# Hybrid network forward pass with attention, convolution and gated recurrence blocks

A Trainium2 kernel in Tile, and a series of changes to it. Each change is traced through the code, then its result is given.

The kernel streams weights in half-chunks through `rawp`, splits each into a high and a low part, and forms each product of these weights from three matmuls that accumulate in a PSUM bank, mostly of `pacc`. `Prog.run` walks the chunks: it prepares halves ahead, runs `c.mm`, flushes the pending evacuations of the chunk before, and lets generator tasks such as attention, convolution and statistics emit their instructions in between. The residual stream stays in SBUF as `X`, sixteen tiles of 128 features, with tokens along the free dimension. `boundary` gathers sums and sums of squares of new residual tiles into `sumd` and `ssum`, and matmuls with `ones` turn them into per-token statistics. Tile derives the semaphores and slot releases from the tile accesses, while `tc.manual_schedule()` leaves the instruction order to the code.

## The inputs

The reference program's inputs, by name, type and shape:

~~~text
x: float32 [1, 256, 2048]
a_norm: float32 [1, 2048]
a_w_in: float32 [1, 2048, 16384]
a_rel_bias: float32 [1, 32, 513]
a_w_out: float32 [1, 4096, 2048]
kv_norm: float32 [2048]
kv_w: float32 [2048, 8192]
f_w: float32 [2048, 32]
f_b: float32 [32]
b_norm: float32 [1, 2048]
b_w_in: float32 [1, 2048, 8192]
b_w_out: float32 [1, 4096, 2048]
final_norm: float32 [2048]
meta_tokens_2: float32 [16, 2048]
ln_in_g_2: float32 [2048]
ln_in_b_2: float32 [2048]
w_in_2: float32 [2, 2048, 5120]
conv_dw_w_2: float32 [2, 31, 512]
conv_dw_b_2: float32 [2, 512]
conv_ln_g_2: float32 [2, 512]
conv_ln_b_2: float32 [2, 512]
conv_pw_w_2: float32 [2, 512, 512]
conv_pw_b_2: float32 [2, 512]
attn_sinks_2: float32 [2, 16]
lru_conv_w_2: float32 [2, 4, 512]
lru_conv_b_2: float32 [2, 512]
lru_wa_2: float32 [2, 8, 64, 64]
lru_ba_2: float32 [2, 512]
lru_wx_2: float32 [2, 8, 64, 64]
lru_bx_2: float32 [2, 512]
lru_lambda_2: float32 [2, 512]
w_out_2: float32 [2, 2048, 2048]
ln_post_g_2: float32 [2, 2048]
ln_post_b_2: float32 [2, 2048]
~~~

## The kernel

This version passes the check below. Parts that the changes do not touch are left out, as marked.

~~~python
import math
from contextlib import ExitStack
import numpy as np
import concourse.bass as bass
import concourse.tile as tile
from concourse import mybir
from concourse._compat import with_exitstack
F32 = mybir.dt.float32
F32R = mybir.dt.float32r
AF = mybir.ActivationFunctionType
ALU = mybir.AluOpType
AX = mybir.AxisListType
PSUM = bass.MemoryType.PSUM
DRAM = bass.MemoryType.DRAM
P = 128
S = 256
NM = 16
L = S + NM
LW = L + 2
HS = 8 * LW
NFIRST = 16
NI = 3
FIN = [(0, 2), (2, 4), (6, 2), (8, 4), (12, 2), (14, 2)]
TAB = 2 * L + 128 + 416 + 16
FILL = 2500.0
MID = 4
SQB = 3
BACK = 4000.0
KT = 16
DM = 2048
DI = 4096
NH = 32
SC_A = 128.0 ** -0.5
SC_2 = 64.0 ** -0.5
NEG = -1.0e30
LOOK = 3
RAWB = 5
ALPHA = 4.0 ** 0.25
N_CONV = 31
BACC = {"dynamic_dma_scratch_size": 1024}
_W = [("a_norm", 16), ("kv_norm", 16), ("b_norm", 16), ("final", 16), ("lng", 16), ("lnb", 16)]
# ... lines 42 to 45 left out
COL = {}
# ... lines 47 to 50 left out
NP_ = _n
class Estimate:
    SETS = {"Exp": "e", "Ln": "e", "Silu": "s", "Sigmoid": "g", "Sqrt": "q", "Tanh": "e"}
# ... lines 54 to 137 left out
class Pool:
    def __init__(self, est, pool, bufs=1):
        self.est, self.pool, self.bufs = est, pool, bufs
    def tile(self, shape, dtype, tag=None, name=None, **k):
        t = self.pool.tile(shape, dtype, **({"tag": tag} if tag else {}), name=name, **k)
        self.est.alloc((id(self), tag or name), k.get("bufs", self.bufs), t)
        return t
class Chunk:
    def __init__(self, mm, begin=None, evac=None, spawn=(), need=(), after=()):
        self.mm, self.begin, self.evac = mm, begin, evac
        self.spawn, self.need, self.after = spawn, need, after
class Prog:
# ... lines 150 to 155 left out
    def add(self, c):
        self.chunks.append(c)
    def load(self, i):
# ... lines 159 to 161 left out
        t = self.raw.tile([P, 1024], F32, tag="raw", name=f"raw{i}")
        self.nc.sync.dma_start(out=t, in_=self.ws[ci][:, 1024 * h:1024 * h + 1024])
        self.rawt[i] = t
    def ahead(self, i):
        while self.loaded <= i:
            self.load(self.loaded)
            self.loaded += 1
    def high(self, i):
        if i < 2 * len(self.chunks):
            self.ahead(i)
            self.ht[i] = [self.hl.tile([P, 1024], F32R, tag="wh", name=f"wh{i}", bufs=LOOK + 2)]
            self.SA.copy(out=self.ht[i][0], in_=self.rawt[i])
    def low(self, i):
        if i < 2 * len(self.chunks):
            Lo = self.hl.tile([P, 1024], F32R, tag="wl", name=f"wl{i}", bufs=LOOK + 1)
# ... lines 177 to 179 left out
    def defer(self, f):
        self.later.append(f)
    def spawn(self, g):
        self.tasks.append(g)
        self.ready[g] = self.est.done
        return g
    def advance(self, g):
# ... lines 187 to 194 left out
        return said
    def step(self, force=False):
        clk = self.est.clk
        late = []
# ... lines 199 to 212 left out
    def drain(self, names):
        n, named = 0, lambda: [g for g in self.tasks if g.gi_code.co_name in names]
        while named():
            e0 = dict(self.est.clk)
            for g in named():
                while g in self.tasks and self.advance(g) == "fill":
                    pass
            if e0 == self.est.clk:
                self.force()
            n += 1
            assert n < 2000, names
    def run(self):
        for i in range(LOOK + 1):
            self.prepare(i)
            self.high(i)
            if i < LOOK:
                self.low(i)
        for i in range(2 * len(self.chunks)):
            ci, h = divmod(i, 2)
            c = self.chunks[ci]
            self.high(i + LOOK + 1)
            self.low(i + LOOK)
            if h == 0:
                if c.need:
                    self.flush()
                    self.drain(c.need)
                if c.begin:
                    c.begin()
            H, Lo = self.ht.pop(i)
            c.mm(h, H, Lo)
            self.flush()
            self.step()
            if h == 1:
                if c.evac:
                    self.pending.append(lambda c=c: (self.drain(c.after), c.evac()))
                for g in c.spawn:
                    self.pending.append(lambda g=g: self.spawn(g()))
        self.flush()
        self.forced = True
        while self.tasks:
            self.step(True)
# ... lines 254 to 259 left out
def hybrid_kernel(ctx: ExitStack, tc: tile.TileContext, A: dict, stop=None, dump=None):
    nc = tc.nc
    ctx.enter_context(tc.manual_schedule())
    const = ctx.enter_context(tc.tile_pool(name="const", bufs=1))
    slot = ctx.enter_context(tc.tile_pool(name="slot", bufs=1))
    rawp = ctx.enter_context(tc.tile_pool(name="rawp", bufs=RAWB))
    hlp = ctx.enter_context(tc.tile_pool(name="hlp", bufs=LOOK + 1))
    com = ctx.enter_context(tc.tile_pool(name="com", bufs=1))
    scope = ctx.enter_context(ExitStack())
    wk = scope.enter_context(tc.tile_pool(name="wk", bufs=1))
    pacc = ctx.enter_context(tc.tile_pool(name="pacc", bufs=3, space=PSUM))
    ps2 = scope.enter_context(tc.tile_pool(name="ps2", bufs=2, space=PSUM))
    ps1 = scope.enter_context(tc.tile_pool(name="ps1", bufs=1, space=PSUM))
    dram = ctx.enter_context(tc.tile_pool(name="dram", bufs=1, space=DRAM))
    est = Estimate()
    V, SA, TE, GP = (Lane(est, e, o) for e, o in (("dve", nc.vector), ("act", nc.scalar), ("pe", nc.tensor), ("pool", nc.gpsimd)))
    const, slot, com, wk, ps1 = (Pool(est, p) for p in (const, slot, com, wk, ps1))
    hlp, pacc, ps2 = Pool(est, hlp, LOOK + 1), Pool(est, pacc, 3), Pool(est, ps2, 2)
    prog = Prog(nc, est, (V, SA), A["wstream"], rawp, hlp)
    pv = const.tile([P, NP_], F32, name="pv")
    def new(tag, name, dt=F32R):
        return [slot.tile([P, 8, LW], dt, tag=tag + c, name=name + c) for c in "ab"]
    def tk(b, kt, c0=0, c1=S):
        return b[kt // 8][:, kt % 8, c0:c1]
    X = new("s0", "X", F32)
    nc.sync.dma_start(out=pv, in_=A["pvec"])
    def x_load(k0):
        nc.sync.dma_start(out=X[k0 // 8][:, k0 % 8:k0 % 8 + 4, NM:L], in_=A["xT"][:, k0:k0 + 4])
    x_load(0)
    ones = const.tile([P, P], F32, name="ones")
    V.memset(ones, 1.0)
    ident = const.tile([P, P], F32, name="ident")
    eps = const.tile([P, 2], F32, name="eps")
    V.memset(eps[:, 0:1], 1e-6)
    V.memset(eps[:, 1:2], 1e-5)
    SA.activation(out=ident[:, 0:1], in_=ones[:, 0:1], func=AF.Copy)
    fb = const.tile([32, 1], F32, name="fb")
    def late_consts():
        nc.sync.dma_start(out=ident, in_=A["ident"])
        nc.sync.dma_start(out=fb, in_=A["f_b"])
    def par(name, i, n=1):
        c = COL[name][0] + i
        return pv[:, c:c + n]
    st = {}
    def mm3(acc, H, Lo, j, mH, mL, first, last):
        w = slice(128 * j, 128 * j + 128)
        TE.matmul(acc, H[:, w], mH, start=first, stop=False)
        TE.matmul(acc, H[:, w], mL, start=False, stop=False)
        TE.matmul(acc, Lo[:, w], mH, start=False, stop=last)
    def fchunk(src, evac, n=S, c0=0, kt0=0, first=True, last=True, key="acc", tiles=16, **kw):
        def begin():
            if first:
                st[key] = pacc.tile([P, 512], F32, tag="acc", name="acc")
        def mm(h, H, Lo):
            a = st[key][:, :n]
            for j in range(8):
                kt = kt0 + 8 * h + j
                mH, mL = src(kt)
                mm3(a, H, Lo, j, mH, mL, first and h == 0 and j == 0, last and h == 1 and j == 7)
                if j < 7 and j % MID == MID - 1:
                    prog.step()
        def ev():
            evac(st_acc.pop())
        st_acc = []
        def mm_(h, H, Lo):
            mm(h, H, Lo)
            if h == 1 and last:
                st_acc.append(st[key])
        prog.add(Chunk(mm_, begin, ev if last else None, **kw))
    def pair(tH, tL, c0, n):
        return lambda kt: (tk(tH, kt, c0, c0 + n), tk(tL, kt, c0, c0 + n))
    def vchunk(half, tH, tL, evac, **kw):
        def begin():
            if half == 0:
                st["v0"] = pacc.tile([P, 512], F32, tag="acc", name="accv0")
                st["v1"] = pacc.tile([P, 512], F32, tag="acc", name="accv1")
        def mm(h, H, Lo):
            for j in range(4):
                kt = 8 * half + 4 * h + j
                w = slice(256 * j, 256 * j + 256)
                f, l = kt == 0, kt == 15
                for t in range(2):
                    a = st[f"v{t}"][:, :256]
                    sH = tk(tH, kt, 128 * t, 128 * t + 128)
                    sL = tk(tL, kt, 128 * t, 128 * t + 128)
                    TE.matmul(a, sH, H[:, w], start=f, stop=False)
                    TE.matmul(a, sH, Lo[:, w], start=False, stop=False)
                    TE.matmul(a, sL, H[:, w], start=False, stop=l)
        prog.add(Chunk(mm, begin, (lambda: evac(st["v0"], st["v1"])) if half == 1 else None, **kw))
    ssum = com.tile([P, L], F32, tag="ssum", name="ssum")
    def sq_acc(x, first, c0=NM, to=None):
# ... lines 351 to 354 left out
        t = com.tile([P, L], F32, tag="sq", name="sq", bufs=SQB)
        SA.activation(out=t[:, c0:], in_=x, func=AF.Square)
        V.tensor_tensor(out=to[:, c0:], in0=to[:, c0:], in1=t[:, c0:], op=ALU.add)
    def sq_acc2(x, first, c0, to):
        if first:
            SA.activation(out=to[:, c0:], in_=x, func=AF.Square)
            return lambda: None
        t = com.tile([P, L], F32, tag="sq", name="sq", bufs=SQB)
        SA.activation(out=t[:, c0:], in_=x, func=AF.Square)
        return lambda: V.tensor_tensor(out=to[:, c0:], in0=to[:, c0:], in1=t[:, c0:], op=ALU.add)
    rs_b = wk.tile([P, S], F32, tag="rs_b", name="rs_b")
    rs_c = wk.tile([P, 2], F32, tag="rs_c", name="rs_c")
    def rms_stats():
        ps = ps2.tile([P, 512], F32, tag="s", name="ps_st")
# ... lines 369 to 372 left out
        SA.activation(out=rs_b, in_=ps[:, :S], func=AF.Sqrt, scale=1.0 / DM, bias=eps[:, 0:1])
        SA.activation(out=rs_c, in_=ps[:, S:S + 2], func=AF.Sqrt, scale=1.0 / DM, bias=eps[:, 0:1])
        V.reciprocal(out=rs_b, in_=rs_b)
        V.reciprocal(out=rs_c, in_=rs_c)
    def gsplit(name, kt, x, h, lo):
        g = par(name, kt)
        SA.activation(out=h, in_=x, func=AF.Copy, scale=g)
        V.scalar_tensor_tensor(out=lo, in0=x, scalar=g, in1=h.bitcast(F32), op0=ALU.mult, op1=ALU.subtract)
    hA = new("s1", "hAH"), new("s2", "hAL")
    def prepare(i):
        if i == 0:
            prog.ahead(0)
            for k0 in (4, 8, 12):
                x_load(k0)
                if k0 == 4:
                    prog.ahead(1)
            prog.ahead(2)
            late_consts()
        for kt in range(*((0, 4), (4, 8), (8, 16))[i]) if i < 3 else ():
            gsplit("a_norm", kt, tk(X, kt, NM, L), tk(hA[0], kt), tk(hA[1], kt))
    prog.prepare = prepare
    def first_stats():
        sq = new("s3", "xsq", F32)
        part = [ssum[:, NM:], com.tile([P, L], F32, tag="sq", name="ssum1", bufs=SQB)[:, NM:]]
        for c in range(2):
            SA.activation(out=sq[c][:, :, NM:L], in_=X[c][:, :, NM:L], func=AF.Square)
            yield
            V.tensor_reduce(out=part[c], in_=sq[c][:, :, NM:L].rearrange("p k t -> p t k"), axis=AX.X, op=ALU.add)
        V.tensor_tensor(out=part[0], in0=part[0], in1=part[1], op=ALU.add)
        yield
        yield from rms_stats()
    cur = {}
    def evq(i, scale):
        def f(acc):
            if i == 0:
                cur["q"] = wk.tile([P, 2, S], F32, tag="q", name="q")
            V.scalar_tensor_tensor(out=cur["q"][:, i], in0=acc[:, :S], scalar=scale, in1=rs_b, op0=ALU.mult, op1=ALU.mult)
        return f
    def evk(i, key):
        def f(acc):
            if i == 0:
                cur[key] = wk.tile([P, 2, S], F32, tag=key, name=key)
            V.tensor_tensor(out=cur[key][:, i], in0=acc[:, :S], in1=rs_b, op=ALU.mult)
        return f
    def evv(a0, a1):
        cur["v"] = wk.tile([P, 2, S], F32, tag="v", name="v")
        SA.activation(out=cur["v"][:, 0], in_=a0[:, :S], func=AF.Copy, scale=rs_c[:, 0:1])
        SA.activation(out=cur["v"][:, 1], in_=a1[:, :S], func=AF.Copy, scale=rs_c[:, 1:2])
    def scores(i):
        q, k = cur["q"], cur["k"]
        s = ps2.tile([P, 512], F32, tag="s", name="s")
# ... lines 424 to 426 left out
    def softmax(s, add0, add1, op):
        e = wk.tile([P, 384], F32, tag="e", name="e", bufs=2)
        m = wk.tile([P, 6], F32, tag="m", name="m", bufs=4)
# ... lines 430 to 438 left out
    def transposes(e):
        t = ps1.tile([P, 512], F32, tag="t", name="t")
# ... lines 441 to 443 left out
    def pt_evac(t):
        pt = wk.tile([P, 384], F32, tag="pt", name="pt", bufs=2)
        SA.copy(out=pt, in_=t[:, :384])
        return pt
    def pv_mm(i, pt, v):
        o = ps2.tile([P, 512], F32, tag="o", name="o")
# ... lines 450 to 453 left out
    def bias_load(g):
        b = wk.tile([P, 2, S], F32, tag="bias", name="bias", bufs=2)
# ... lines 456 to 461 left out
    def att_a(g):
        def att_task():
            b = cur.pop("bias")
            if g + 1 < 16:
                cur["bias"] = bias_load(g + 1)
            s0 = scores(0)
            yield
            e0 = softmax(s0, b[:, 0, 127::-1], b[:, 0, 255::-1], ALU.add)
            yield
            s1 = scores(1)
            t0 = transposes(e0)
            yield
            pt0 = pt_evac(t0)
            e1 = softmax(s1, b[:, 1, 127::-1], b[:, 1, 255::-1], ALU.add)
            yield
            t1 = transposes(e1)
            yield
            pt1 = pt_evac(t1)
            v = cur["v"]
            o = [pv_mm(0, pt0, v), pv_mm(1, pt1, v)]
            cur["o"] = o
        return att_task
# ... lines 484 to 501 left out
    combm = com.tile([P, NM], F32, tag="combm", name="combm")
    def meta_task():
        mt = wk.tile([P, KT, NM], F32, tag="dec", name="mt", bufs=2)
# ... lines 505 to 507 left out
        r = wk.tile([P, 2, NM], F32, tag="mr", name="mr")
        V.tensor_reduce(out=r[:, 0], in_=mt.rearrange("p k t -> p t k"), axis=AX.X, op=ALU.add)
        ps = ps1.tile([P, 512], F32, tag="t", name="ps_m")
# ... lines 511 to 519 left out
        ps = ps1.tile([P, 512], F32, tag="t", name="ps_m2")
        TE.matmul(ps[:, 0:NM], ones, r[:, 1], start=True, stop=True)
        yield
        SA.activation(out=combm, in_=ps[:, 0:NM], func=AF.Sqrt, scale=1.0 / DM, bias=eps[:, 1:2])
        V.reciprocal(out=combm, in_=combm)
    cur["bias"] = bias_load(0)
    st["fs"] = prog.spawn(first_stats())
    for g in range(16):
        mv = pair(hA[0], hA[1], 0, S)
        fchunk(mv, evq(0, SC_A))
        fchunk(mv, evq(1, SC_A))
        fchunk(mv, evk(0, "k"))
        if g == 0:
            first = [c.evac for c in prog.chunks]
            for c in prog.chunks[:2]:
                c.evac, c.begin = None, lambda: st.update(acc=ps2.tile([P, 512], F32, tag="o", name="acc0"))
            prog.chunks[2].evac, prog.chunks[2].after = (lambda: [e() for e in first]), ("first_stats",)
        fchunk(mv, evk(1, "k"), spawn=[att_a(g)] + ([meta_task] if g == 1 else []))
        vchunk(0, hA[0], hA[1], evv)
        vchunk(1, hA[0], hA[1], evv)
        fchunk(mv, evk(0, "g"))
        fchunk(mv, evk(1, "g"), spawn=[gate_a(g)])
    def ogsrc(kt):
        H, Lo = og[kt // 16]
# ... lines 544 to 547 left out
        def f(acc):
            x = tk(X, m, NM, L)
            V.tensor_tensor(out=x, in0=acc[:, :S], in1=x, op=ALU.add)
            if m == 0:
                hkv[0].extend(new("s1", "hkvH"))
                hkv[1].extend(new("s2", "hkvL"))
            gsplit("kv_norm", m, x, tk(hkv[0], m), tk(hkv[1], m))
            sq_acc(x, m == 0)
# ... lines 556 to 574 left out
    cumd = dram.tile([NH, S], F32, name="cumd")
    cumq = wk.tile([P, 2, NH], F32, tag="cumq", name="cumq")
    def ev_f(acc):
        z = wk.tile([32, S], F32, tag="f0", name="fz")
        V.tensor_tensor(out=z, in0=acc[0:32, :S], in1=rs_b[0:32], op=ALU.mult)
        cur["z"] = z
    def f_task():
        z = cur.pop("z")
        V.tensor_scalar(out=z, in0=z, scalar1=fb, scalar2=None, op0=ALU.add)
        y = wk.tile([32, S], F32, tag="f1", name="fy")
        u = wk.tile([32, S], F32, tag="f2", name="fu")
        w = wk.tile([32, S], F32, tag="f3", name="fw")
# ... lines 587 to 596 left out
        t = ps1.tile([P, 512], F32, tag="t", name="tq")
# ... lines 598 to 609 left out
    def cum_load(g):
        t = wk.tile([P, 2, S], F32, tag="bias", name="cb", bufs=2)
        nc.sync.dma_start(out=t, in_=cumd[2 * g:2 * g + 2, :].partition_broadcast(P))
        return t
    cmask = wk.tile([P, S], F32, tag="cmask", name="cmask")
    def att_b(g):
        def att_task():
# ... lines 617 to 620 left out
            for i in range(2):
                x = wk.tile([P, 384], F32, tag="dec", name="dec", bufs=2)
# ... lines 623 to 686 left out
    def get():
        while not (banks and (prog.forced or min(banks) <= est.clk["pe"])):
            yield
        return bank()
    def bank():
        t = banks.pop(banks.index(min(banks)))
        b = B2["ps"].tile([P, 512], F32, tag="g", name="bank")
        est.use[b.tensor.name] = [(0, P, 0, 512, t, True, "")]
        return b
# ... lines 696 to 699 left out
    def put(b):
        banks.append(est.last)
    def wide(ap, n):
        return ap.unsqueeze(1).to_broadcast([P, n, ap.shape[-1]])
    B2 = {}
    sumd = com.tile([P, L], F32, tag="sumd", name="sumd")
    shift = com.tile([P, L], F32, tag="shift", name="shift")
    def open_block2():
        scope.close()
        B2["ps"] = ctx.enter_context(tc.tile_pool(name="psg", bufs=5, space=PSUM))
        w = Pool(est, ctx.enter_context(tc.tile_pool(name="wk2", bufs=1)))
        B2["wk"] = w
        tb = w.tile([P, TAB], F32, tag="tabs", name="tabs")
# ... lines 713 to 716 left out
        B2["sx2"] = w.tile([P, L], F32, tag="agt", name="sx2", bufs=4)
        B2["vpad"] = w.tile([P, 4, 32], F32, tag="vpad", name="vpad")
        V.memset(B2["vpad"], 0.0)
        B2["vm"] = w.tile([P, 4, 256], F32, tag="vm", name="vm")
        V.memset(B2["vm"], 0.0)
        B2["ptm"] = w.tile([P, 2, 64], F32, tag="ptm", name="ptm")
        V.memset(B2["ptm"], 0.0)
    def boundary(gname, bname, c0, first, move, slots=None, last=False):
        S_ = {"todo": [], "c": False, "late": []}
        n = L - c0
        def shift_task():
            b = yield from get()
            TE.matmul(b[:, :n], ones, shift[:, c0:], start=True, stop=True)
            yield
            SA.activation(out=shift[:, c0:], in_=b[:, :n], func=AF.Copy, scale=1.0 / 512)
            put(b)
            S_["c"] = True
        def fin(m):
            x = tk(X, m, c0, L)
            if first:
                V.scalar_tensor_tensor(out=x, in0=x, scalar=par("final", m), in1=shift[:, c0:], op0=ALU.mult, op1=ALU.subtract)
            else:
                V.tensor_tensor(out=x, in0=x, in1=shift[:, c0:], op=ALU.subtract)
            if move:
                y, h, lo, g = tk(X, m, 0, L), tk(B2["hH"], m, 0, L), tk(B2["hL"], m, 0, L), par(gname, m)
                SA.activation(out=h, in_=y, func=AF.Copy, scale=g)
                S_["late"].append(lambda: V.scalar_tensor_tensor(out=lo, in0=y, scalar=g, in1=h.bitcast(F32), op0=ALU.mult, op1=ALU.subtract))
            if last and m == 15:
                B2["sq15"] = com.tile([P, L], F32, tag="sq", name="sq15", bufs=SQB)
                SA.activation(out=B2["sq15"][:, c0:], in_=x, func=AF.Square)
                return
            S_["late"].append(sq_acc2(x, m == 0, c0, ssum))
            if m == 0:
                SA.copy(out=sumd[:, c0:], in_=x)
            else:
                S_["late"].append(lambda: V.tensor_tensor(out=sumd[:, c0:], in0=sumd[:, c0:], in1=x, op=ALU.add))
        def run_late():
            for f in S_["late"]:
                f()
            S_["late"] = []
        def late_task():
            yield
            run_late()
        def post(m):
            if not (last and m == 15):
                run_late()
            x = tk(X, m, c0, L)
            if m == 0 and move:
                B2["hH"], B2["hL"] = new(slots[0], "dH"), new(slots[1], "dL")
                for c in range(2):
                    for j, nm in ((L, gname), (L + 1, bname)):
                        p = par(nm, 8 * c, 8).unsqueeze(2)
                        h, lo = B2["hH"][c][:, :, j:j + 1], B2["hL"][c][:, :, j:j + 1]
                        SA.copy(out=h, in_=p)
                        V.tensor_tensor(out=lo, in0=p, in1=h.bitcast(F32), op=ALU.subtract)
            if first:
                S_["late"].append(sq_acc2(x, m == 0, c0, B2["sx2"]))
            if m < 4:
                t = shift[:, c0:]
                if first and m == 0:
                    V.tensor_scalar(out=t, in0=x, scalar1=par("final", m), scalar2=None, op0=ALU.mult)
                elif first:
                    V.scalar_tensor_tensor(out=t, in0=x, scalar=par("final", m), in1=t, op0=ALU.mult, op1=ALU.add)
                elif m == 0:
                    SA.copy(out=t, in_=x)
                else:
                    V.tensor_tensor(out=t, in0=x, in1=t, op=ALU.add)
                if m == 3:
                    S_["g"] = prog.spawn(shift_task())
            S_["todo"].append(m)
            if m > 3:
                while not S_["c"]:
                    prog.advance(S_["g"])
                for _ in range(16 if m == 15 else 2 if m % 3 == 2 else 1):
                    if S_["todo"]:
                        fin(S_["todo"].pop(0))
            if m == 15:
                run_late()
            else:
                prog.spawn(late_task())
        return post
    def ln_stats(c0, first):
        def ln_task():
            n = L - c0
            b1 = yield from get()
            TE.matmul(b1[:, :n], ones, ssum[:, c0:], start=True, stop=True)
            b2 = yield from get()
            TE.matmul(b2[:, :n], ones, sumd[:, c0:], start=True, stop=True)
            b3 = None
            if first:
                b3 = yield from get()
                TE.matmul(b3[:, :n], ones, B2["sx2"][:, c0:], start=True, stop=True)
            yield
            comb = com.tile([P, L], F32, tag="comb", name="comb")
            nb = com.tile([P, L], F32, tag="nb", name="nb")
            c, b = comb[:, c0:], nb[:, c0:]
            SA.activation(out=b, in_=b2[:, :n], func=AF.Copy, scale=1.0 / DM)
            V.tensor_tensor(out=c, in0=b, in1=b, op=ALU.mult)
            V.scalar_tensor_tensor(out=c, in0=b1[:, :n], scalar=1.0 / DM, in1=c, op0=ALU.mult, op1=ALU.subtract)
            V.tensor_scalar(out=c, in0=c, scalar1=0.0, scalar2=None, op0=ALU.max)
            if first:
                r = shift[:, c0:]
                SA.activation(out=r, in_=b3[:, :n], func=AF.Sqrt, scale=1.0 / DM, bias=eps[:, 0:1])
                V.reciprocal(out=r, in_=r)
                V.tensor_tensor(out=c, in0=c, in1=r, op=ALU.mult)
                V.tensor_tensor(out=c, in0=c, in1=r, op=ALU.mult)
            SA.activation(out=c, in_=c, func=AF.Sqrt, scale=1.0, bias=eps[:, 1:2])
            V.reciprocal(out=c, in_=c)
            if first:
                V.tensor_tensor(out=c, in0=c, in1=r, op=ALU.mult)
                put(b3)
                V.tensor_copy(out=comb[:, 0:NM], in_=combm)
                V.memset(nb[:, 0:NM], 0.0)
            V.scalar_tensor_tensor(out=b, in0=b, scalar=-1.0, in1=c, op0=ALU.mult, op1=ALU.mult)
            put(b1)
            put(b2)
            B2["comb"], B2["nb"] = comb, nb
        return ln_task
    def resid(m, ab, gsc, bsc, c0):
        x = tk(X, m, c0, L)
        V.tensor_tensor(out=x, in0=x, in1=ab[0][:, c0:], op=ALU.mult)
        V.tensor_tensor(out=x, in0=x, in1=ab[1][:, c0:], op=ALU.add)
        SA.activation(out=x, in_=x, func=AF.Identity, scale=gsc, bias=bsc)
    def ev_x2(m):
        post = post_in
        def f(acc):
            if m == 0:
                open_block2()
            x = tk(X, m, NM, L)
            V.tensor_tensor(out=x, in0=acc[:, :S], in1=x, op=ALU.add)
            post(m)
# ... lines 848 to 855 left out
    if stop == "B":
        prog.run()
        return
    def hsrc(c0):
        return lambda kt: (tk(B2["hH"], kt, c0, LW), tk(B2["hL"], kt, c0, LW))
    def carve(ap, off, n, w=L):
        return ap[:, off:off + n * w].rearrange("p (t n) -> p t n", n=w)
    def layer(l):
        cq = 0 if l == 0 else NM
        nq = L - cq
        T = {}
        F = {}
        def flag(f):
            F[f] = est.done
        def wait(*fs):
            while not all(f in F and (prog.forced or F[f] <= est.clk["pe"]) for f in fs):
                yield
        gin, bin_ = (("lng", "lnb") if l == 0 else ("pg0", "pb0"))
        sd, sn = (("s5", "s6"), ("s2", "s3")) if l == 0 else (("s2", "s3"), ("s5", "s6"))
        def ev(c0, dst, func=AF.Identity, then=None):
            n = L - c0
            def f(acc):
                comb, nb = T["ab"]
                w2 = B2["wk"].tile([P, 2], F32, tag="w2", name="w2", bufs=3)
                t = B2["wk"].tile([P, L], F32, tag="evt", name="evt", bufs=2)
                V.tensor_tensor(out=t[:, c0:], in0=acc[:, :n], in1=comb[:, c0:], op=ALU.mult)
                V.tensor_copy(out=w2, in_=acc[:, n:n + 2])
                V.scalar_tensor_tensor(out=t[:, c0:], in0=nb[:, c0:], scalar=w2[:, 0:1], in1=t[:, c0:], op0=ALU.mult, op1=ALU.add)
                SA.activation(out=dst(), in_=t[:, c0:], func=func, bias=w2[:, 1:2], scale=1.0)
                if then:
                    then()
            return f
        def ev1(c0, dst, func=AF.Identity, then=None):
            def f(acc):
                SA.activation(out=dst(), in_=acc[:, :L - c0], func=func)
                if then:
                    then()
            return f
        def half(tag, name):
            return slot.tile([P, HS], F32, tag=tag, name=name)
        def begin_layer():
# ... lines 897 to 906 left out
            T["k"] = B2["wk"].tile([P, 2, L], F32, tag="k", name="k")
            T["vt"] = B2["wk"].tile([P, 2, 256], F32, tag="vt", name="vt")
# ... lines 909 to 937 left out
        def glu(i):
            def then():
                cv, sg = T["cv"], T["sg"]
                def f():
                    V.tensor_tensor(out=T["cpad"][:, i, 30:], in0=cv, in1=sg, op=ALU.mult)
                    flag(("c", i))
                prog.defer(f)
            return then
        def cv_dst():
            T["cv"] = B2["wk"].tile([P, L], F32, tag="cv", name="cv", bufs=2)
            return T["cv"]
        def sg_dst():
            T["sg"] = B2["wk"].tile([P, L], F32, tag="sg", name="sg")
            return T["sg"]
        def conv_task():
# ... lines 953 to 964 left out
            sm = B2["wk"].tile([P, L], F32, tag="csm", name="csm")[:, :nq]
            V.tensor_reduce(out=sm, in_=y.rearrange("p i t -> p t i"), axis=AX.X, op=ALU.add)
            yield
            b = yield from get()
            TE.matmul(b[:, :nq], ones, sm, start=True, stop=True)
            yield
            SA.activation(out=sm, in_=b[:, :nq], func=AF.Copy, scale=1.0 / 512)
            put(b)
            yield
            V.tensor_tensor(out=y, in0=y, in1=wide(sm, 4), op=ALU.subtract)
            SA.activation(out=q2, in_=y, func=AF.Square)
            yield
            V.tensor_reduce(out=sm, in_=q2.rearrange("p i t -> p t i"), axis=AX.X, op=ALU.add)
            yield
            b = yield from get()
            TE.matmul(b[:, :nq], ones, sm, start=True, stop=True)
            yield
            SA.activation(out=sm, in_=b[:, :nq], func=AF.Sqrt, scale=1.0 / 512, bias=eps[:, 1:2])
# ... lines 983 to 990 left out
            ca = slot.tile([P, 8, LW], F32R, tag="s1b", name="ca")
# ... lines 992 to 1005 left out
            def e():
                for i, a in acc:
                    y = T["cg"][:, i, cq:]
                    V.scalar_tensor_tensor(out=y, in0=a[:, :nq], scalar=par(f"pwb{l}", i), in1=y, op0=ALU.add, op1=ALU.mult)
                    put(a)
            prog.pending.append(e)
        def rot(x, c0, name):
            def rot_task():
# ... lines 1014 to 1016 left out
                t = B2["wk"].tile([P, L], F32, tag="rt", name="rt", bufs=2)[:, c0:]
# ... lines 1018 to 1043 left out
        def att(p):
            def att2_task():
                yield from wait(*[("q", 4 * p + h) for h in range(4)], ("k", p), "v", *(["sc0"] if p else []))
                q, k, w = T["q"], T["k"], B2["wk"]
                m = w.tile([P, 2, 2, 4], F32, tag="am", name="am")
                nm = w.tile([P, 2, 2, 4], F32, tag="anm", name="anm")
                dn = w.tile([P, 2, 2, 4], F32, tag="adn", name="adn")
                es = w.tile([P, 2, 2, 4], F32, tag="aes", name="aes")
# ... lines 1052 to 1090 left out
                def pt_evac(bk):
                    t = w.tile([P, 512], F32, tag="pts", name="pts", bufs=3)
# ... lines 1093 to 1100 left out
                pmt = w.tile([P, 512], F32, tag="pmt", name="pmt")
# ... lines 1102 to 1139 left out
        def meta_queries(p):
            q, k, w = T["q"], T["k"], B2["wk"]
            qm = w.tile([P, 64], F32, tag="qm", name="qm")
# ... lines 1143 to 1151 left out
            e = w.tile([64, 2, NM], F32, tag="me", name="me")
            z = w.tile([64, 4, 2], F32, tag="mz", name="mz")
# ... lines 1154 to 1161 left out
            for b in range(2):
                SA.activation(out=e[:, b], in_=e[:, b], func=AF.Exp, bias=z[:, 1, b:b + 1], scale=1.0, accum_out=z[:, 2, b:b + 1])
            SA.activation(out=z[:, 3], in_=z[:, 3], func=AF.Exp)
            yield
            V.tensor_tensor(out=z[:, 2], in0=z[:, 2], in1=z[:, 3], op=ALU.add)
            V.reciprocal(out=z[:, 2], in_=z[:, 2])
            V.tensor_tensor(out=e, in0=e, in1=z[:, 2].unsqueeze(2).to_broadcast([64, 2, NM]), op=ALU.mult)
            yield
            bk = yield from get()
            for b in range(2):
                TE.transpose(bk[0:NM, 64 * b:64 * b + 64], e[:, b], ident[0:64, 0:64])
            yield
            SA.copy(out=B2["ptm"][0:NM].rearrange("p b n -> p (b n)"), in_=bk[0:NM, 0:128])
# ... lines 1175 to 1188 left out
        def lru_prep_task():
            z = B2["wk"].tile([P, 5, 4], F32, tag="cl", name="cl")
# ... lines 1191 to 1200 left out
        def lru_task():
# ... lines 1202 to 1214 left out
            for j, (dst, bn) in enumerate(((r, "ba"), (iv, "bx"))):
                for i in range(4):
                    b = yield from get()
                    TE.matmul(b[:, :L], T["lw"][:, 4 * j + i], xr[:, i], start=True, stop=True)
                    yield
                    SA.activation(out=dst[:, i], in_=b[:, :L], func=AF.Identity, bias=par(f"{bn}{l}", i), scale=1.0)
                    put(b)
            for x in (r, iv):
                SA.activation(out=x, in_=x, func=AF.Sigmoid)
            yield
            V.tensor_tensor(out=iv, in0=iv, in1=xr, op=ALU.mult)
            cl = T["cl"]
            for i in range(4):
                SA.activation(out=tmp[:, i], in_=r[:, i], func=AF.Exp, scale=cl[:, 3, i:i + 1])
                SA.activation(out=r[:, i], in_=r[:, i], func=AF.Tanh, scale=cl[:, 4, i:i + 1])
            yield
            SA.activation(out=xr, in_=tmp, func=AF.Square)
            yield
            V.scalar_tensor_tensor(out=r, in0=xr, scalar=1.0, in1=r, op0=ALU.add, op1=ALU.mult)
            yield
            SA.activation(out=r, in_=r, func=AF.Sqrt)
            yield
            V.tensor_tensor(out=r, in0=r, in1=iv, op=ALU.mult)
            yield
            for i in range(4):
# ... lines 1240 to 1242 left out
            yield
            yield from wait("rg")
            V.tensor_tensor(out=T["rg"][:, :, cq:], in0=xr[:, :, cq:], in1=T["rg"][:, :, cq:], op=ALU.mult)
            flag("lru")
        def silu_rg():
            SA.activation(out=T["rg"][:, :, cq:], in_=T["rg"][:, :, cq:], func=AF.Silu)
            flag("rg")
        def hsplit(src, dst, kt0, n=4):
            h, lo = (T[d][:, kt0:kt0 + n, :nq] if len(src.shape) == 3 else T[d][:, kt0, :nq] for d in dst)
            SA.copy(out=h, in_=src)
            yield
            V.tensor_tensor(out=lo, in0=src, in1=h.bitcast(F32), op=ALU.subtract)
        def ag_dst(t):
            while t > 3 and ("mix", t - 4) not in F:
                prog.force()
            T["ag", t] = B2["wk"].tile([P, L], F32, tag="agt", name="agt", bufs=4)
            return T["ag", t][:, cq:]
        def mix_att(t, dst, kt):
            yield from wait(f"attm{t // 4}", ("ag", t))
            a = T["q"][:, t, cq:]
            V.tensor_tensor(out=a, in0=a, in1=T["ag", t][:, cq:], op=ALU.mult)
            flag(("mix", t))
            yield from hsplit(a, dst, kt)
        def mix_tiles(pair):
            for k, tag in pair:
                T[k] = slot.tile([P, 8, LW], F32R, tag=tag, name="mix" + k)
        def mix_lo():
            yield from wait("lru")
            mix_tiles((("H0", sd[0] + "a"), ("L0", sd[0] + "b")))
            yield from hsplit(T["rg"][:, :, cq:], ("H0", "L0"), 0)
            yield
            for t in range(4):
                yield from mix_att(t, ("H0", "L0"), 4 + t)
                yield
        def mix_hi():
            yield from wait("sc1")
            mix_tiles((("H1", sd[1] + "a"), ("L1", sd[1] + "b")))
            for t in range(4):
                yield from mix_att(4 + t, ("H1", "L1"), t)
                yield
            yield from wait("pw")
            for i in range(2):
                yield from hsplit(T["cg"][:, 2 * i:2 * i + 2, cq:], ("H1", "L1"), 4 + 2 * i, 2)
        def hs(kt):
            return tk(T["hH"], kt, 0, L), tk(T["hL"], kt, 0, L)
        def hq(kt):
            return tk(T["hH"], kt, cq, L), tk(T["hL"], kt, cq, L)
        mark = lambda f: (lambda: flag(f))
        first_chunk = len(prog.chunks)
        def pchunk(c0, dst, func=AF.Identity, then=None, **kw):
            k = len(prog.chunks) - first_chunk
            if k < NFIRST:
                fchunk(hsrc(c0), ev(c0, dst, func, then), n=LW - c0, **kw)
            else:
                kw["need"] = ("norm_task",) if k == NFIRST else ()
                fchunk(hs if c0 == 0 else hq, ev1(c0, dst, func, then), n=L - c0, **kw)
                if k == NFIRST:
                    c = prog.chunks[-1]
                    bg = c.begin
                    c.begin = lambda: (bg(), begin_scratch())
        for i in range(4):
            pchunk(0, cv_dst, after=("ln_task",) if i == 0 else (), spawn=[norm_task, lru_prep_task, conv_task] if i == 0 else [])
# ... lines 1305 to 1315 left out
        for i in range(4):
            pchunk(0, lambda i=i: T["rpad"][:, i, 3:], then=mark(("rx", i)), spawn=[lru_task] if i == 0 else [])
        for i in range(4):
            pchunk(cq, lambda i=i: T["rg"][:, i, cq:], then=silu_rg if i == 3 else None)
        for i in range(4):
            pchunk(cq, lambda i=i: T["cg"][:, i, cq:], then=silu_cg if i == 3 else None)
        for t in range(8):
            pchunk(cq, lambda t=t: ag_dst(t), AF.Silu, then=mark(("ag", t)), spawn=[mix_lo, mix_hi] if t == 0 else [])
        post = boundary(f"pg{l}", f"pb{l}", cq, False, l == 0, ("s2", "s3"), l == 1)
        def ev_o(m):
            def f(acc):
                x = tk(X, m, cq, L)
                V.scalar_tensor_tensor(out=x, in0=x, scalar=ALPHA, in1=acc[:, :nq], op0=ALU.mult, op1=ALU.add)
                post(m)
            return f
        def msrc(kt):
            return T["H%d" % (kt // 8)][:, kt % 8, :nq], T["L%d" % (kt // 8)][:, kt % 8, :nq]
        two = {}
        def two_mm(m0, hh):
            def mm(h, H, Lo):
                m = m0 + h
                if hh == 0:
                    two[m] = pacc.tile([P, 512], F32, tag="acc", name="acct") if m < 3 else take()
                for j in range(8):
                    mH, mL = msrc(8 * hh + j)
                    mm3(two[m][:, :nq], H, Lo, j, mH, mL, hh == 0 and j == 0, hh == 1 and j == 7)
            return mm
        def two_ev(m0):
            def f():
                for m in (m0, m0 + 1):
                    ev_o(m)(two[m])
                    if m > 2:
                        put(two[m])
            return f
        for i in range(NI):
            if i == NI - 1:
                prog.add(Chunk(pw_mm, need=("conv_task",), evac=lambda: flag("pw")))
            prog.add(Chunk(two_mm(2 * i, 0), need=("mix_lo",) if i == 0 else ()))
        for i in range(NI):
            prog.add(Chunk(two_mm(2 * i, 1), need=("mix_hi",) if i == 0 else (), evac=two_ev(2 * i)))
        for m in range(2 * NI, 16):
            fchunk(msrc, ev_o(m), n=nq, spawn=[ln_stats(cq, False)] if m == 15 and l == 0 else [])
    layer(0)
    layer(1)
    prog.run()
    b1, b2 = bank(), bank()
    for b, u, w in ((b2, sumd[:, NM:], tk(X, 15, NM, L)), (b1, ssum[:, NM:], B2["sq15"][:, NM:])):
        TE.matmul(b[:, :S], ones, u, start=True, stop=False)
        TE.matmul(b[:, :S], ones, w, start=False, stop=True)
    mean, c = (com.tile([P, L], F32, tag=t, name=t)[:, NM:] for t in ("nb", "comb"))
    SA.activation(out=mean, in_=b2[:, :S], func=AF.Copy, scale=1.0 / DM)
    SA.activation(out=c, in_=b2[:, :S], func=AF.Square, scale=1.0 / DM)
    Y = [X[m // 8][:, m % 8:m % 8 + n, NM:L] for m, n in FIN]
    def sub(i):
        V.tensor_tensor(out=Y[i], in0=Y[i], in1=wide(mean, FIN[i][1]), op=ALU.subtract)
    sub(0)
    V.scalar_tensor_tensor(out=c, in0=b1[:, :S], scalar=1.0 / DM, in1=c, op0=ALU.mult, op1=ALU.subtract)
    V.tensor_scalar(out=c, in0=c, scalar1=0.0, scalar2=None, op0=ALU.max)
    SA.activation(out=c, in_=c, func=AF.Sqrt, scale=1.0, bias=eps[:, 1:2])
    sub(1)
    V.reciprocal(out=c, in_=c)
    for i, (m0, n) in enumerate(FIN):
        V.tensor_tensor(out=Y[i], in0=Y[i], in1=wide(c, n), op=ALU.mult)
        if i + 2 < len(FIN):
            sub(i + 2)
        for m in range(m0, m0 + n):
            x = tk(X, m, NM, L)
            if m < 13:
                SA.activation(out=x, in_=x, func=AF.Identity, scale=par("pg1", m), bias=par("pb1", m))
            else:
                V.tensor_scalar(out=x, in0=x, scalar1=par("pg1", m), scalar2=par("pb1", m), op0=ALU.mult, op1=ALU.add)
        nc.sync.dma_start(out=A["out"][:, m0:m0 + n], in_=Y[i])
def consts():
    f = np.float32
    i = np.arange(128)
    c = {"ident": np.eye(128, dtype=np.float32)}
    m = np.zeros((128, 256), np.float32)
    m[:, 128:] = np.where(i[None, :] > i[:, None], np.float32(-NEG), np.float32(0.0))
    c["cmask"] = m
    inv = f(500000.0) ** (-np.arange(8, dtype=f) / f(8))
    ang = np.arange(L, dtype=f)[None, :] * inv[:, None].astype(f)
    t = np.zeros((128, TAB), f)
    t[:, 0:L] = 1.0
    for b in (0, 64):
        for d in range(16):
            t[b + d, 0:L] = np.cos(ang[d % 8])
            t[b + d, L:2 * L] = np.sin(ang[d % 8])
        for d in range(8):
            t[b + d + 8, 2 * L + b + d] = -1.0
            t[b + d, 2 * L + b + d + 8] = 1.0
    k = t[:, 2 * L + 128:2 * L + 128 + 416]
    neg = f(NEG)
    k[:, 16:144] = np.where(i[None, :] > i[:, None], neg, f(0.0))
    k[:, 160:288] = np.where(i[None, :] <= i[:, None], neg, f(0.0))
    k[:, 288:416] = np.where(i[None, :] > i[:, None], neg, f(0.0))
    j = np.arange(16)
    t[0:64, 2 * L + 544:2 * L + 560] = np.where(j[None, :] > (np.arange(64) % 16)[:, None], neg, f(0.0))
    c["tabs"] = t
    return c
def pack(w, k0, c0, nk=16, nc_=128):
    b = w[k0:k0 + 128 * nk, c0:c0 + nc_].reshape(nk, 128, nc_).transpose(1, 0, 2)
    return b.reshape(128, nk * nc_)
# ... lines 1418 to 1477 left out
    def vec(v):
        return v.reshape(-1, 128).T
    pv = np.zeros((128, NP_), np.float32)
    def put(name, x):
        c, n = COL[name]
        pv[:, c:c + n] = x
# ... lines 1484 to 1509 left out
def kernel(**inputs):
# ... lines 1511 to 1514 left out
    A = {k[3:]: nc.dram_tensor(k, v.shape, mybir.dt.from_np(v.dtype), kind="ExternalInput").ap() for k, v in arrays.items()}
    A["out"] = nc.dram_tensor("out", (P, KT, S), F32, kind="ExternalOutput").ap()
# ... lines 1517 to 1522 left out
~~~

## The check

Each version is built for the chip and then run in the instruction-level simulator with its race detector on. The run must end, and the outputs must be finite and agree with the reference within bounds. A version can fail by a data race (a PSUM bank conflict among them), a semaphore race, a deadlock, NaN or inf, wrong values, a read of memory that it has not written, or a refusal by the build. The simulator fills memory that was never written with NaN and refuses most reads of bytes that still belong to an earlier tile. Tile gives a tile its slot at its first write; tiles of one tag take their slots in the order in which the code first writes them, while other ready work may be reordered; a deadlock over slots is found when the kernel is built.

## Change 1, to the kernel above

~~~diff
--- before.py
+++ after.py
@@ -20,7 +20,6 @@
 HS = 8 * LW
 NFIRST = 16
 NI = 3
-FIN = [(0, 2), (2, 4), (6, 2), (8, 4), (12, 2), (14, 2)]
 TAB = 2 * L + 128 + 416 + 16
 FILL = 2500.0
 MID = 4
@@ -754,12 +753,8 @@
             for f in S_["late"]:
                 f()
             S_["late"] = []
-        def late_task():
-            yield
+        def post(m):
             run_late()
-        def post(m):
-            if not (last and m == 15):
-                run_late()
             x = tk(X, m, c0, L)
             if m == 0 and move:
                 B2["hH"], B2["hL"] = new(slots[0], "dH"), new(slots[1], "dL")
@@ -792,8 +787,6 @@
                         fin(S_["todo"].pop(0))
             if m == 15:
                 run_late()
-            else:
-                prog.spawn(late_task())
         return post
     def ln_stats(c0, first):
         def ln_task():
@@ -1321,7 +1314,7 @@
             pchunk(cq, lambda i=i: T["cg"][:, i, cq:], then=silu_cg if i == 3 else None)
         for t in range(8):
             pchunk(cq, lambda t=t: ag_dst(t), AF.Silu, then=mark(("ag", t)), spawn=[mix_lo, mix_hi] if t == 0 else [])
-        post = boundary(f"pg{l}", f"pb{l}", cq, False, l == 0, ("s2", "s3"), l == 1)
+        post = boundary(f"pg{l}", f"pb{l}", cq, False, l == 0, ("s2", "s3"))
         def ev_o(m):
             def f(acc):
                 x = tk(X, m, cq, L)
@@ -1358,33 +1351,11 @@
     layer(0)
     layer(1)
     prog.run()
-    b1, b2 = bank(), bank()
-    for b, u, w in ((b2, sumd[:, NM:], tk(X, 15, NM, L)), (b1, ssum[:, NM:], B2["sq15"][:, NM:])):
-        TE.matmul(b[:, :S], ones, u, start=True, stop=False)
-        TE.matmul(b[:, :S], ones, w, start=False, stop=True)
-    mean, c = (com.tile([P, L], F32, tag=t, name=t)[:, NM:] for t in ("nb", "comb"))
-    SA.activation(out=mean, in_=b2[:, :S], func=AF.Copy, scale=1.0 / DM)
-    SA.activation(out=c, in_=b2[:, :S], func=AF.Square, scale=1.0 / DM)
-    Y = [X[m // 8][:, m % 8:m % 8 + n, NM:L] for m, n in FIN]
-    def sub(i):
-        V.tensor_tensor(out=Y[i], in0=Y[i], in1=wide(mean, FIN[i][1]), op=ALU.subtract)
-    sub(0)
-    V.scalar_tensor_tensor(out=c, in0=b1[:, :S], scalar=1.0 / DM, in1=c, op0=ALU.mult, op1=ALU.subtract)
-    V.tensor_scalar(out=c, in0=c, scalar1=0.0, scalar2=None, op0=ALU.max)
-    SA.activation(out=c, in_=c, func=AF.Sqrt, scale=1.0, bias=eps[:, 1:2])
-    sub(1)
-    V.reciprocal(out=c, in_=c)
-    for i, (m0, n) in enumerate(FIN):
-        V.tensor_tensor(out=Y[i], in0=Y[i], in1=wide(c, n), op=ALU.mult)
-        if i + 2 < len(FIN):
-            sub(i + 2)
-        for m in range(m0, m0 + n):
-            x = tk(X, m, NM, L)
-            if m < 13:
-                SA.activation(out=x, in_=x, func=AF.Identity, scale=par("pg1", m), bias=par("pb1", m))
-            else:
-                V.tensor_scalar(out=x, in0=x, scalar1=par("pg1", m), scalar2=par("pb1", m), op0=ALU.mult, op1=ALU.add)
-        nc.sync.dma_start(out=A["out"][:, m0:m0 + n], in_=Y[i])
+    ab = B2["comb"], B2["nb"]
+    for m in range(16):
+        resid(m, ab, par("pg1", m), par("pb1", m), NM)
+        if m % 4 == 3:
+            nc.sync.dma_start(out=A["out"][:, m - 3:m + 1], in_=X[m // 8][:, m % 8 - 3:m % 8 + 1, NM:L])
 def consts():
     f = np.float32
     i = np.arange(128)
~~~

The change drops `late_task`, no longer asks for the `last` handling of tile 15, and ends the kernel with `resid` on `B2["comb"]` and `B2["nb"]` in place of the inline normalisation. Two things are to be checked: whether every deferred addition reaches `ssum` and `sumd` once `run_late` is called only from `post`, and whether `B2["comb"]` and `B2["nb"]` hold layer 1's statistics when `resid` reads them.

`fin` queues its additions in `S_["late"]`, and `post(m)` now opens with `run_late()`, so what one call leaves is emitted at the head of the next. At `m == 15` the loop pops what `todo` still holds and `run_late()` follows. The call of `boundary` no longer passes `l == 1`, so `last` is `False` and `fin(15)` does not return early. All sixteen tiles of layer 1 reach `ssum` and `sumd`.

`B2["comb"], B2["nb"] = comb, nb` ends `ln_task`. The chunk loop spawns that task with `if m == 15 and l == 0 else []`, and the diff keeps this condition, so for `l = 1` the list is empty. After `prog.run()`, `ab` takes the tiles that layer 0's closing `ln_task` stored: the reciprocal deviation of layer 0's output and its negated mean times that.

That task ran with `c0 = cq = 0`, so the columns from `NM` on are written and the read is legal and finite. `resid` multiplies layer 1's `x` by another tensor's per-token scale and adds its offset, so the outputs have wrong values.

Verdict: it gives wrong values.

Result: the version gave wrong values.

~~~text
output 0 (1, 256, 2048): relative error 6.856e-01 (under 2e-2 is asked for); farthest at (0, 139, 699): -1.238491177558899 for -4.435297966003418
~~~

## Change 2, to the kernel above

~~~diff
--- before.py
+++ after.py
@@ -1354,37 +1354,15 @@
         for i in range(NI):
             prog.add(Chunk(two_mm(2 * i, 1), need=("mix_hi",) if i == 0 else (), evac=two_ev(2 * i)))
         for m in range(2 * NI, 16):
-            fchunk(msrc, ev_o(m), n=nq, spawn=[ln_stats(cq, False)] if m == 15 and l == 0 else [])
+            fchunk(msrc, ev_o(m), n=nq, spawn=[ln_stats(cq, False)] if m == 15 else [])
     layer(0)
     layer(1)
     prog.run()
-    b1, b2 = bank(), bank()
-    for b, u, w in ((b2, sumd[:, NM:], tk(X, 15, NM, L)), (b1, ssum[:, NM:], B2["sq15"][:, NM:])):
-        TE.matmul(b[:, :S], ones, u, start=True, stop=False)
-        TE.matmul(b[:, :S], ones, w, start=False, stop=True)
-    mean, c = (com.tile([P, L], F32, tag=t, name=t)[:, NM:] for t in ("nb", "comb"))
-    SA.activation(out=mean, in_=b2[:, :S], func=AF.Copy, scale=1.0 / DM)
-    SA.activation(out=c, in_=b2[:, :S], func=AF.Square, scale=1.0 / DM)
-    Y = [X[m // 8][:, m % 8:m % 8 + n, NM:L] for m, n in FIN]
-    def sub(i):
-        V.tensor_tensor(out=Y[i], in0=Y[i], in1=wide(mean, FIN[i][1]), op=ALU.subtract)
-    sub(0)
-    V.scalar_tensor_tensor(out=c, in0=b1[:, :S], scalar=1.0 / DM, in1=c, op0=ALU.mult, op1=ALU.subtract)
-    V.tensor_scalar(out=c, in0=c, scalar1=0.0, scalar2=None, op0=ALU.max)
-    SA.activation(out=c, in_=c, func=AF.Sqrt, scale=1.0, bias=eps[:, 1:2])
-    sub(1)
-    V.reciprocal(out=c, in_=c)
-    for i, (m0, n) in enumerate(FIN):
-        V.tensor_tensor(out=Y[i], in0=Y[i], in1=wide(c, n), op=ALU.mult)
-        if i + 2 < len(FIN):
-            sub(i + 2)
-        for m in range(m0, m0 + n):
-            x = tk(X, m, NM, L)
-            if m < 13:
-                SA.activation(out=x, in_=x, func=AF.Identity, scale=par("pg1", m), bias=par("pb1", m))
-            else:
-                V.tensor_scalar(out=x, in0=x, scalar1=par("pg1", m), scalar2=par("pb1", m), op0=ALU.mult, op1=ALU.add)
-        nc.sync.dma_start(out=A["out"][:, m0:m0 + n], in_=Y[i])
+    ab = B2["comb"], B2["nb"]
+    for m in range(16):
+        resid(m, ab, par("pg1", m), par("pb1", m), NM)
+        if m % 4 == 3:
+            nc.sync.dma_start(out=A["out"][:, m - 3:m + 1], in_=X[m // 8][:, m % 8 - 3:m % 8 + 1, NM:L])
 def consts():
     f = np.float32
     i = np.arange(128)
~~~

The change spawns `ln_stats` after layer 1 as well and replaces the inline closing normalisation with `resid`, leaving `boundary` and its `last` argument as they are. Two things are to be checked: whether `ssum` and `sumd` include tile 15 when layer 1's `ln_stats` multiplies them by `ones`, and whether `B2["comb"]` and `B2["nb"]` are layer 1's tiles before the first `resid` reads them.

`boundary` is still called with `l == 1` as `last`. In layer 1, `fin(15)` subtracts `shift`, writes the square of the tile to `B2["sq15"]` and returns. The `return` stands above `sq_acc2(x, m == 0, c0, ssum)` and above the addition to `sumd`. Tiles 0 to 14 are added; tile 15 is not. The removed closing lines supplied it through a second matmul into each bank, with `tk(X, 15, NM, L)` and `B2["sq15"]`. `ln_task` has one matmul per bank, on `ssum` and on `sumd`, yet still scales by `1.0 / DM`.

The statistics therefore sum 1920 features and divide by 2048. With tile 15 at average energy and a small mean the variance comes out at about 15/16 of its value, and the reciprocal deviation is too large by the square root of 16/15, about 1.033, for every token. The mean lacks tile 15 as well.

The tiles themselves are the right ones: the spawn is appended after chunk 15's `evac`, `run` loops `while self.tasks`, and `ab` is read after `prog.run()`. `resid` thus applies layer 1's own but incomplete statistics, and the outputs have wrong values.

Verdict: it gives wrong values.

Result: the version gave wrong values.

~~~text
output 0 (1, 256, 2048): relative error 3.406e-02 (under 2e-2 is asked for); farthest at (0, 32, 2002): 4.486963272094727 for 4.287054538726807
~~~

## Change 3, to the kernel above

This one passes the check and is taken as given; later changes start from it.

~~~diff
--- before.py
+++ after.py
@@ -20,7 +20,6 @@
 HS = 8 * LW
 NFIRST = 16
 NI = 3
-FIN = [(0, 2), (2, 4), (6, 2), (8, 4), (12, 2), (14, 2)]
 TAB = 2 * L + 128 + 416 + 16
 FILL = 2500.0
 MID = 4
@@ -528,12 +527,10 @@
         mv = pair(hA[0], hA[1], 0, S)
         fchunk(mv, evq(0, SC_A))
         fchunk(mv, evq(1, SC_A))
+        if g == 0:
+            c0, c1 = prog.chunks
+            c1.evac, c1.after, c0.evac = (lambda a=c0.evac, b=c1.evac: (a(), b())), ("first_stats",), None
         fchunk(mv, evk(0, "k"))
-        if g == 0:
-            first = [c.evac for c in prog.chunks]
-            for c in prog.chunks[:2]:
-                c.evac, c.begin = None, lambda: st.update(acc=ps2.tile([P, 512], F32, tag="o", name="acc0"))
-            prog.chunks[2].evac, prog.chunks[2].after = (lambda: [e() for e in first]), ("first_stats",)
         fchunk(mv, evk(1, "k"), spawn=[att_a(g)] + ([meta_task] if g == 1 else []))
         vchunk(0, hA[0], hA[1], evv)
         vchunk(1, hA[0], hA[1], evv)
@@ -721,7 +718,7 @@
         V.memset(B2["vm"], 0.0)
         B2["ptm"] = w.tile([P, 2, 64], F32, tag="ptm", name="ptm")
         V.memset(B2["ptm"], 0.0)
-    def boundary(gname, bname, c0, first, move, slots=None, last=False):
+    def boundary(gname, bname, c0, first, move, slots=None):
         S_ = {"todo": [], "c": False, "late": []}
         n = L - c0
         def shift_task():
@@ -741,10 +738,6 @@
                 y, h, lo, g = tk(X, m, 0, L), tk(B2["hH"], m, 0, L), tk(B2["hL"], m, 0, L), par(gname, m)
                 SA.activation(out=h, in_=y, func=AF.Copy, scale=g)
                 S_["late"].append(lambda: V.scalar_tensor_tensor(out=lo, in0=y, scalar=g, in1=h.bitcast(F32), op0=ALU.mult, op1=ALU.subtract))
-            if last and m == 15:
-                B2["sq15"] = com.tile([P, L], F32, tag="sq", name="sq15", bufs=SQB)
-                SA.activation(out=B2["sq15"][:, c0:], in_=x, func=AF.Square)
-                return
             S_["late"].append(sq_acc2(x, m == 0, c0, ssum))
             if m == 0:
                 SA.copy(out=sumd[:, c0:], in_=x)
@@ -754,12 +747,8 @@
             for f in S_["late"]:
                 f()
             S_["late"] = []
-        def late_task():
-            yield
+        def post(m):
             run_late()
-        def post(m):
-            if not (last and m == 15):
-                run_late()
             x = tk(X, m, c0, L)
             if m == 0 and move:
                 B2["hH"], B2["hL"] = new(slots[0], "dH"), new(slots[1], "dL")
@@ -792,8 +781,6 @@
                         fin(S_["todo"].pop(0))
             if m == 15:
                 run_late()
-            else:
-                prog.spawn(late_task())
         return post
     def ln_stats(c0, first):
         def ln_task():
@@ -1321,7 +1308,7 @@
             pchunk(cq, lambda i=i: T["cg"][:, i, cq:], then=silu_cg if i == 3 else None)
         for t in range(8):
             pchunk(cq, lambda t=t: ag_dst(t), AF.Silu, then=mark(("ag", t)), spawn=[mix_lo, mix_hi] if t == 0 else [])
-        post = boundary(f"pg{l}", f"pb{l}", cq, False, l == 0, ("s2", "s3"), l == 1)
+        post = boundary(f"pg{l}", f"pb{l}", cq, False, l == 0, ("s2", "s3"))
         def ev_o(m):
             def f(acc):
                 x = tk(X, m, cq, L)
@@ -1354,37 +1341,15 @@
         for i in range(NI):
             prog.add(Chunk(two_mm(2 * i, 1), need=("mix_hi",) if i == 0 else (), evac=two_ev(2 * i)))
         for m in range(2 * NI, 16):
-            fchunk(msrc, ev_o(m), n=nq, spawn=[ln_stats(cq, False)] if m == 15 and l == 0 else [])
+            fchunk(msrc, ev_o(m), n=nq, spawn=[ln_stats(cq, False)] if m == 15 else [])
     layer(0)
     layer(1)
     prog.run()
-    b1, b2 = bank(), bank()
-    for b, u, w in ((b2, sumd[:, NM:], tk(X, 15, NM, L)), (b1, ssum[:, NM:], B2["sq15"][:, NM:])):
-        TE.matmul(b[:, :S], ones, u, start=True, stop=False)
-        TE.matmul(b[:, :S], ones, w, start=False, stop=True)
-    mean, c = (com.tile([P, L], F32, tag=t, name=t)[:, NM:] for t in ("nb", "comb"))
-    SA.activation(out=mean, in_=b2[:, :S], func=AF.Copy, scale=1.0 / DM)
-    SA.activation(out=c, in_=b2[:, :S], func=AF.Square, scale=1.0 / DM)
-    Y = [X[m // 8][:, m % 8:m % 8 + n, NM:L] for m, n in FIN]
-    def sub(i):
-        V.tensor_tensor(out=Y[i], in0=Y[i], in1=wide(mean, FIN[i][1]), op=ALU.subtract)
-    sub(0)
-    V.scalar_tensor_tensor(out=c, in0=b1[:, :S], scalar=1.0 / DM, in1=c, op0=ALU.mult, op1=ALU.subtract)
-    V.tensor_scalar(out=c, in0=c, scalar1=0.0, scalar2=None, op0=ALU.max)
-    SA.activation(out=c, in_=c, func=AF.Sqrt, scale=1.0, bias=eps[:, 1:2])
-    sub(1)
-    V.reciprocal(out=c, in_=c)
-    for i, (m0, n) in enumerate(FIN):
-        V.tensor_tensor(out=Y[i], in0=Y[i], in1=wide(c, n), op=ALU.mult)
-        if i + 2 < len(FIN):
-            sub(i + 2)
-        for m in range(m0, m0 + n):
-            x = tk(X, m, NM, L)
-            if m < 13:
-                SA.activation(out=x, in_=x, func=AF.Identity, scale=par("pg1", m), bias=par("pb1", m))
-            else:
-                V.tensor_scalar(out=x, in0=x, scalar1=par("pg1", m), scalar2=par("pb1", m), op0=ALU.mult, op1=ALU.add)
-        nc.sync.dma_start(out=A["out"][:, m0:m0 + n], in_=Y[i])
+    ab = B2["comb"], B2["nb"]
+    for m in range(16):
+        resid(m, ab, par("pg1", m), par("pb1", m), NM)
+        if m % 4 == 3:
+            nc.sync.dma_start(out=A["out"][:, m - 3:m + 1], in_=X[m // 8][:, m % 8 - 3:m % 8 + 1, NM:L])
 def consts():
     f = np.float32
     i = np.arange(128)
~~~

## Change 4, on top of change 3

~~~diff
--- before.py
+++ after.py
@@ -1149,7 +1149,6 @@
             for b in range(2):
                 SA.activation(out=e[:, b], in_=e[:, b], func=AF.Exp, bias=z[:, 1, b:b + 1], scale=1.0, accum_out=z[:, 2, b:b + 1])
             SA.activation(out=z[:, 3], in_=z[:, 3], func=AF.Exp)
-            yield
             V.tensor_tensor(out=z[:, 2], in0=z[:, 2], in1=z[:, 3], op=ALU.add)
             V.reciprocal(out=z[:, 2], in_=z[:, 2])
             V.tensor_tensor(out=e, in0=e, in1=z[:, 2].unsqueeze(2).to_broadcast([64, 2, NM]), op=ALU.mult)
@@ -1204,10 +1203,8 @@
                     b = yield from get()
                     TE.matmul(b[:, :L], T["lw"][:, 4 * j + i], xr[:, i], start=True, stop=True)
                     yield
-                    SA.activation(out=dst[:, i], in_=b[:, :L], func=AF.Identity, bias=par(f"{bn}{l}", i), scale=1.0)
+                    SA.activation(out=dst[:, i], in_=b[:, :L], func=AF.Sigmoid, bias=par(f"{bn}{l}", i), scale=1.0)
                     put(b)
-            for x in (r, iv):
-                SA.activation(out=x, in_=x, func=AF.Sigmoid)
             yield
             V.tensor_tensor(out=iv, in0=iv, in1=xr, op=ALU.mult)
             cl = T["cl"]
@@ -1216,7 +1213,6 @@
                 SA.activation(out=r[:, i], in_=r[:, i], func=AF.Tanh, scale=cl[:, 4, i:i + 1])
             yield
             SA.activation(out=xr, in_=tmp, func=AF.Square)
-            yield
             V.scalar_tensor_tensor(out=r, in0=xr, scalar=1.0, in1=r, op0=ALU.add, op1=ALU.mult)
             yield
             SA.activation(out=r, in_=r, func=AF.Sqrt)
~~~

The change applies `Sigmoid` directly while evacuating the gate matmuls in `lru_task` and removes one `yield` there and one in `meta_queries`. Two things are to be checked: whether every slice of `r` and `iv` holds the biased sigmoid before its readers and before `put(b)` recycles the bank, and whether the vector operations on `z` and `xr` stay ordered after their ScalarE writes without the yields.

The loop makes eight trips, `j` over `r` and `iv` and `i` over four slices, each with its own matmul and evacuation. An ACTIVATE computes `func(scale * in + bias)`, as the Trainium skill ("ScalarE: Activation LUTs") states, so `AF.Sigmoid` with `bias=par(f"{bn}{l}", i)` and `scale=1.0` writes what `Identity` and a second pass wrote. All eight slices are written before `V.tensor_tensor(out=iv, in0=iv, in1=xr, op=ALU.mult)` and the `Exp` and `Tanh` reads of `r`. The activation that reads `b` is emitted before `put(b)`, and a later `bank` tile in that slot waits for this recorded read.

A `yield` only hands emission to other tasks; it carries no wait. In `meta_queries` the addition reads `z[:, 2]` from `accum_out` and `z[:, 3]` from the `Exp`, both emitted above it. In `lru_task` the `scalar_tensor_tensor` reads `xr` from the `Square` just above and `r` from `Tanh`. Tile turns these read-after-write accesses into semaphore waits of VectorE on ScalarE. The ScalarE writes take inputs emitted earlier, so the adjacent vector instructions wait on nothing later in the program.

Verdict: it passes the check.

Result: the version passed the check.
